# A change to a kernel

A Trainium2 kernel in raw Bass. Each change is traced through the code before it is run; then its result is given, and at the end why.

## The inputs

From the reference program:

~~~python
D_MODEL = 1024
BATCH = 1
SEQ = 1024
DEPTH = 1
MEM_LEN = 256
NORM_EPS = 1e-6
MLA_HEADS = 8
MLA_NOPE_DIM = 64
MLA_ROPE_DIM = 32
MLA_QK_DIM = MLA_NOPE_DIM + MLA_ROPE_DIM
MLA_V_DIM = 64
MLA_Q_RANK = 192
MLA_KV_RANK = 128
ROPE_BASE = 10000.0
Q_BLOCK = 128
HG_HEADS = 4
HG_KEY_DIM = 128
HG_VAL_DIM = 128
HG_CHUNK = 64
MLA_WIDTH = MLA_HEADS * MLA_V_DIM
HG_FWIDTH = HG_HEADS * HG_KEY_DIM
HG_WIDTH = HG_HEADS * HG_VAL_DIM
MIX_WIDTH = MLA_WIDTH + HG_WIDTH
IN_SIZES = (MLA_Q_RANK, MLA_KV_RANK, MLA_ROPE_DIM, HG_FWIDTH, HG_FWIDTH, HG_FWIDTH, HG_WIDTH, HG_WIDTH)
IN_WIDTH = sum(IN_SIZES)
X_HEADS = 4
X_HEAD_DIM = D_MODEL // X_HEADS
MOE_GROUPS = 8
MOE_PER_GROUP = 8
MOE_EXPERTS = MOE_GROUPS * MOE_PER_GROUP
MOE_TOP_K = 2
MOE_HIDDEN = 256
MOE_BLOCK = 128
_first_inputs = first_inputs
SSM_GROUP = 16
SSM_WIDTH = D_MODEL // 2
SSM_GROUPS = SSM_WIDTH // SSM_GROUP
SSM_STATE = 64
CONV_WIDTH = D_MODEL
CONV_K = 3
D_FF = 4 * D_MODEL
DT_MIN = 1e-3
DT_MAX = 1e-1
def setup_inputs(seed=0):
    out = dict(first_inputs(seed))
    for name, value in second_inputs(seed + 1).items():
        if name != "x":
            out[name + "_2"] = value
    return out
def setup_inputs(seed=0):
    import zlib
    import numpy as np
    out = dict(_drawn_inputs(seed))
    spreads = {}
    factors = {'norm_ffn': 8.0,
     'moe_w_group': 3.831,
     'moe_b_group': 8.0,
     'moe_w_expert': 4.103,
     'moe_b_expert': 8.0,
     'moe_w_gate': 3.809,
     'moe_w_up': 3.583,
     'moe_w_down': 3.585,
     'norm_mix_g_2': 59.373,
     'b_in_2': 59.419,
     'lam_re_2': 64.0,
     'lam_im_2': 64.0,
     'log_dt_2': 64.0,
     'ssm_b_re_2': 64.0,
     'ssm_b_im_2': 64.0,
     'ssm_c_re_2': 64.0,
     'ssm_c_im_2': 64.0,
     'ssm_d_2': 200.0,
     'w_glu_a_2': 3.276,
     'w_glu_b_2': 23.905,
     'conv_b_2': 200.0,
     'norm_mlp_g_2': 200.0,
     'norm_final_g_2': 22.885}
    for name, (base, spread) in spreads.items():
        noise = np.random.default_rng([zlib.crc32(name.encode()), seed]).standard_normal(out[name].shape)
        drawn = base * np.exp(spread * noise) if base else spread * noise
        out[name] = jnp.asarray(drawn.astype(out[name].dtype))
    for name, factor in factors.items():
        out[name] = (out[name] * factor).astype(out[name].dtype)
    return out
~~~

## The kernel

This version passes the check below. Parts that the changes do not touch are left out, as marked.

~~~python
import math
from contextlib import ExitStack
import numpy as np
import concourse.bass as bass
from concourse import mybir
P = 128
F32 = mybir.dt.float32
F32R = mybir.dt.float32r
BF16 = mybir.dt.bfloat16
I32 = mybir.dt.int32
ALU = mybir.AluOpType
ACT = mybir.ActivationFunctionType
AX = mybir.AxisListType.X
T = 1024
NT = T // P
D = 1024
KD = D // P
EPS = 1e-6
CH = 512
# ... lines 20 to 22 left out
HALF = ROPE // 2
# ... lines 24 to 27 left out
MEM = 256
XH, XD = 4, 256
G, PG, E, EH = 8, 8, 64, 256
# ... lines 31 to 33 left out
NBLK = PAIRED + OVB
# ... lines 35 to 46 left out
    def __init__(self, eng, sem, tally):
        self.eng, self.sem, self.tally = eng, sem, tally
# ... lines 49 to 54 left out
        self.nc, self.ctx, self.n, self.live, self.spent, self.held = nc, ctx, 0, [], [], []
# ... lines 56 to 60 left out
    def chain(self, name, eng):
        sem, tally = self.own[name]
        return Chain(eng, sem, tally)
    def sem(self, name):
        self.n += 1
        self.live.append(self.nc.alloc_semaphore(f"{name}_{self.n}"))
        return self.live[-1]
    def hold_sem(self, name):
        self.held.append(self.nc.alloc_semaphore(name))
        return self.held[-1]
# ... lines 71 to 73 left out
    def recycle(self, most=60):
        if len(self.live) > most:
            self.spent += self.live
            self.live = []
# ... lines 78 to 84 left out
    def keep_busy(self, bank, n):
        for _ in range(n):
            self.nc.tensor.matmul(bank[:, 0:P], self.ident[:], self.ones[:], start=True, stop=True)
def sbuf(ctx, nc, name, shape, dt=F32):
    return ctx.enter_context(nc.sbuf_tensor(name, shape, dt))
def twins(ctx, nc, name, other, shape):
    tensor = sbuf(ctx, nc, name, shape)
    return tensor, nc.alloc_sbuf_tensor_at(other, shape, F32, offset=nc.sbuf_base - 4 * math.prod(shape[1:]))
# ... lines 93 to 96 left out
    rows = a["x"][0].rearrange("(m p) d -> p m d", p=P)
# ... lines 98 to 131 left out
def norm_transpose(c, name, src, dst, gain, tiles, keep=None):
# ... lines 133 to 135 left out
        junk = sbuf(ctx, nc, f"{name}_junk", [P, D])
        ssq = sbuf(ctx, nc, f"{name}_ssq", [P, tiles])
        rstd = sbuf(ctx, nc, f"{name}_rstd", [P, tiles])
        normed = sbuf(ctx, nc, f"{name}_normed", [P, 2, D])
        ps = psum(ctx, nc, f"{name}_ps", 4)
        squared, scale_ready, row_ready, turned, evacuated = [
            c.sem(f"{name}_{x}") for x in ("squared", "scale_ready", "row_ready", "turned", "evacuated")]
        kept = [c.sem(f"{name}_kept{b}") for b in range(2)]
# ... lines 144 to 189 left out
def norm_split(c, name, src, dst, gain, tiles, room=None, loads=(), arrived=None, fetch=None,
               gain_in=None, ahead=None, first=None, stream=None, following=None, sums_of=None):
# ... lines 192 to 195 left out
    tiles = len(blocks)
    rows = lambda n: blocks[n][0][:, blocks[n][1]]
    part = lambda n, i: blocks[n][2][i][:, :, blocks[n][1] * P:(blocks[n][1] + 1) * P]
    with ExitStack() as ctx:
        ssq = sbuf(ctx, nc, f"{name}_ssq", [P, tiles])
        rstd = sbuf(ctx, nc, f"{name}_rstd", [P, tiles])
        if room is None:
            room = sbuf(ctx, nc, f"{name}_room", [P, 3 * D])[:]
        junk, normed = room[:, 2 * D:3 * D], room[:, 0:2 * D].rearrange("p (b d) -> p b d", b=2)
        ps = psum(ctx, nc, f"{name}_ps", 8)
        summed, rooted, inverted, row_ready, turned, high_ready, evacuated = [c.sem(f"{name}_{x}") for x in (
            "summed", "rooted", "inverted", "row_ready", "turned", "high_ready", "evacuated")]
# ... lines 208 to 211 left out
        sums = lambda m: ps[:, 2 * (m % 4):2 * (m % 4) + 2, :].rearrange("p b (k t) -> p (b k) t", t=P)
# ... lines 213 to 313 left out
    def __init__(self, w, rows, src, evacuate, engine, tokens=None, then=None, finish=None, after=0,
                 ready=None, tiles=None, places=None):
        self.tiles, self.places = tiles, places
        self.w, self.rows, self.evacuate, self.engine, self.then = w, rows, evacuate, engine, then
        self.src, self.nk, self.finish, self.after, self.ready = src, w.shape[1], finish, after, ready
        self.tokens = tokens or (lambda b: slice(b * P, (b + 1) * P))
class Stream:
    def __init__(self, c, ctx, name, kp=2, cuts=2, at=None):
# ... lines 322 to 332 left out
    def begin(self, sp, jobs):
        for s, (_, _, w) in enumerate(self.pieces(jobs)[:2]):
            self.load(sp, s, w)
        self.started = 2
# ... lines 337 to 339 left out
        raw, (high, _) = self.first_pieces(self.pieces(jobs)[0][2])
# ... lines 341 to 343 left out
        raw, (high, low) = self.first_pieces(self.pieces(jobs)[0][2])
        dve.wait_ge(ready, 1)
        self.c.nc.vector.tensor_tensor(low.bitcast(F32R), raw, high, ALU.subtract).then_inc(done, 1)
def project(c, name, stream, jobs, banks=8, source=None, source_at=0, side=None, following=None, fetch=None, tail=None,
            busy=(0, 0)):
# ... lines 349 to 351 left out
    n, started, before, precut = len(pieces), stream.started, list(c.arrivals), stream.precut
    tiles = [list(j.tiles or range(banks)) for j in jobs]
    places = [list(j.places or range(banks)) for j in jobs]
    multiplied = [sum(len(tiles[i]) for i, _, _ in pieces[:s]) for s in range(n + 1)]
    stream.started = stream.precut = 0
# ... lines 357 to 360 left out
        ps = psum(ctx, nc, f"{name}_ps", banks if side and side.banks else 8)
# ... lines 362 to 367 left out
        high_ready, low_ready, products = [c.sem(f"{name}_{x}") for x in ("high_ready", "low_ready", "products")]
        next_high, next_low = c.sem(f"{name}_next_high"), c.sem(f"{name}_next_low")
        emptied = {e: c.sem(f"{name}_{e}_emptied") for e in ("scalar", "vector")}
# ... lines 371 to 380 left out
        def part(s, which):
            return stream.cut[:, s % cuts, which, :, :pieces[s][2].shape[-1]]
# ... lines 383 to 524 left out
        ps = psum(ctx, nc, f"{name}_ps", 8)
        turned, high_ready, emptied = [c.sem(f"{name}_{x}") for x in ("turned", "high_ready", "emptied")]
        sums = lambda n: ps[:, n % 8].rearrange("p (k t) -> p k t", t=P)
# ... lines 528 to 551 left out
        ps = psum(ctx, nc, f"{name}_ps", 8)
        turned = c.sem(f"{name}_turned")
        out = [c.sem(f"{name}_out{e}") for e in range(2)]
        def run(eng, copy, parity):
            for n in range(parity, len(items), 2):
                eng.wait_ge(turned, n + 1)
                evacuate(n, ps[:, n % 8], copy).then_inc(out[parity], 1)
# ... lines 559 to 588 left out
        bias = sbuf(ctx, nc, f"{name}_bias", [P, n])
        total = sbuf(ctx, nc, f"{name}_total", [P, n])
        inv = sbuf(ctx, nc, f"{name}_inv", [P, n])
        scored, bias_ready, probs_ready, turned, mixed, stored = [
            c.sem(f"{name}_{x}") for x in
            ("scored", "bias_ready", "probs_ready", "turned", "mixed", "stored")]
        copied = [c.sem(f"{name}_copied{s}") for s in range(nsb)]
# ... lines 596 to 695 left out
        top, bias, total, inv = [sbuf(ctx, nc, f"{name}_{x}", [P, n]) for x in ("top", "bias", "total", "inv")]
        scored, bias_ready, probs_ready, scaled, turned, mixed, stored = [
            c.sem(f"{name}_{x}") for x in
            ("scored", "bias_ready", "probs_ready", "scaled", "turned", "mixed", "stored")]
        copied = [c.sem(f"{name}_copied{s}") for s in range(nsb)]
# ... lines 701 to 707 left out
        def due(x):
            p, e = divmod(x, 4)
            heads = [0] if x < 0 else [1] if x == 0 else [2 * p + 2] if e == 1 else [2 * p + 3] if e == 3 else []
            return x + 1 if x + 1 < n // per else None, [h for h in heads if h < MH]
# ... lines 712 to 835 left out
    meaned, rooted = c.sem(f"{name}_meaned"), c.sem(f"{name}_rooted")
# ... lines 837 to 851 left out
def wide_norm(c, name, x, junk, ssq, width, gain, store=None):
    nc = c.nc
    c.recycle()
    tiles, groups = x.shape[1], x.shape[2]
    rooted, scaled = c.sem(f"{name}_rooted"), c.sem(f"{name}_scaled")
# ... lines 857 to 887 left out
    for part in (PI_A, PI_B, PI_C):
# ... lines 889 to 892 left out
    do = c.chain("gpsimd", pool)
# ... lines 894 to 900 left out
        do(nc.gpsimd.affine_select(out=blocks(now), in_=blocks(c.ones[:]), compare_op=ALU.is_ge, fill=0.0,
                                   base=0, pattern=[[-w, P // w], [0, w]], channel_multiplier=1))
        do(nc.gpsimd.affine_select(out=blocks(now), in_=blocks(now), compare_op=ALU.is_ge, fill=0.0,
                                   base=w - 1, pattern=[[w, P // w], [0, w]], channel_multiplier=-1))
# ... lines 905 to 916 left out
        whole, mine = lies("hg_whole", [P, 2, 2, T // 2], 48), lies("hg_mine", [P, 2, T], 56)
# ... lines 918 to 920 left out
        ps = psum(ctx, nc, "hg_ps", 8)
# ... lines 922 to 925 left out
        merged, turned, copied, update, stepped, summed, evacuated = [per_slot(n) for n in (
            "merged", "turned", "copied", "update", "stepped", "summed", "evacuated")]
# ... lines 928 to 1124 left out
    def vector(self, dve, s):
        pass
    def scalar(self, act, s):
        pass
# ... lines 1129 to 1134 left out
    def gpsimd(self, pool):
        pass
# ... lines 1137 to 1145 left out
    def sums(self, m):
        ps, b = (self.tail_ps, 2 * m) if m < NT // 2 else (self.ps, 4 + 2 * (m % 2))
        return ps[:, b:b + 2].rearrange("p b (k t) -> p (b k) t", t=P)
    def part(self, m, i):
        return self.dst[i][:, :, m * P:(m + 1) * P]
# ... lines 1151 to 1200 left out
    def scalar(self, act, s):
        for m in {1: (4, 5), 2: (6,), 3: (7,)}.get(s, ()):
            self.high(act, m)
    def vector(self, dve, s):
        for m, step in {0: ((4, "scale"), (5, "scale")), 1: ((4, "low"), (6, "scale"), (5, "low"), (7, "scale")),
                        2: ((6, "low"),), 3: ((7, "low"),)}.get(s, ()):
            self.scale(dve, m) if step == "scale" else self.low(dve, m)
# ... lines 1208 to 1233 left out
    def vector(self, dve, s):
        if self.dve is None:
            self.dve = self.vector_steps(dve)
        self.turn(self.dve, s, 2.5)
    def scalar(self, act, s):
        if self.act is None:
            self.act = self.scalar_steps(act)
        self.turn(self.act, s, 1.5)
# ... lines 1242 to 1554 left out
PRODUCTS = (("A11", "B11", 0, True), ("A12", "B21", 1, True), ("S2", "T2", 0, False), ("S4", "B22", 1, True),
            ("S1", "T1", 0, False), ("S3", "T3", 1, True), ("A22", "T4", 1, False))
TAKES = ((("11", True),), (("11", False),), (("21", True),), (("12", True),), (("12", False), ("22", True)),
# ... lines 1558 to 1561 left out
USES = {name: q for q, names in enumerate(PRODUCTS) for name in names[:2]}
FINAL = ("11", "12", "22", "21")
SLOTS = {"B11": (0, 1), "T1": (0, 2), "B21": (1, 1), "T2": (2, 3), "T4": (2, 4), "B22": (3, 1), "T3": (3, 2)}
# ... lines 1565 to 1573 stand in the diff
class Beside:
    def opened(self, ps):
        pass
    def fetch(self, sp):
# ... lines 1578 to 1586 left out
    def scalar(self, act, g):
        pass
    def scalar_end(self, act):
        pass
    def vector(self, dve, g):
        pass
# ... lines 1593 to 1600 left out
    def vector_end(self, dve):
        pass
    def opening(self, pe):
        pass
    def before(self, pe, g):
# ... lines 1606 to 1608 left out
    def tensor_end(self, pe):
        pass
class Sevens:
    def __init__(self, c, name, units, slots, sums, a_ring, w_ring, beside, started=1, keep=False):
        self.c, self.nc, self.units, self.name, self.beside, self.started = c, c.nc, units, name, beside, started
        self.slots, self.sums, self.a_ring, self.w_ring = slots, sums, a_ring, w_ring
        sem = lambda n: (c.hold_sem if keep else c.sem)(f"{name}_{n}")
# ... lines 1616 to 1618 left out
        self.summed, self.products, self.added, self.copied, self.made = [sem(n) for n in (
            "summed", "products", "added", "copied", "made")]
        self.adds, self.copies = [], []
        adds = copies = 0
        for u, unit in enumerate(units):
# ... lines 1624 to 1630 stand in the diff
        return g // 14, g % 14 // 2, g % 2
    def at(self, u, q):
        return 7 * u + q
    def split(self, u, name, h):
# ... lines 1635 to 1669 left out
    def act_ready(self, eng, u, name, h):
        made = self.units[u].made
# ... lines 1672 to 1675 left out
    def high_a(self, act, g):
# ... lines 1677 to 1687 left out
    def high_w(self, act, g):
# ... lines 1689 to 1695 left out
    def low_a(self, dve, g):
# ... lines 1697 to 1702 left out
    def low_w(self, dve, g):
        u, q, h = self.piece(g)
        dve.wait_ge(self.w_high, g + 1)
        self.nc.vector.tensor_tensor(self.w_part(g, 1).bitcast(F32R), self.w_slot(PRODUCTS[q][1], h),
                                     self.w_part(g, 0), ALU.subtract).then_inc(self.w_low, 1)
    def sum(self, dve, u, name, h):
        nc, out = self.nc, self.a_sum(name, h)
        if name == "S1":
            self.act_ready(dve, u, "A22", h)
            self.act_ready(dve, u, "A21", h)
            if u:
                dve.wait_ge(self.a_low, self.split(u - 1, "S1", h))
            ins = nc.vector.tensor_tensor(out, self.a_block(u, "A22", h), self.a_block(u, "A21", h), ALU.subtract)
        elif name == "S2":
            if u:
                dve.wait_ge(self.a_low, self.split(u - 1, "S3", h))
            dve.wait_ge(self.summed, self.sum_done(u, "S1", h))
            ins = nc.vector.scalar_tensor_tensor(out, self.a_sum("S1", h), -1.0, self.a_block(u, "A11", h),
                                                 ALU.mult, ALU.subtract)
        elif name == "S4":
            dve.wait_ge(self.a_low, self.split(u, "S2", h))
            ins = nc.vector.scalar_tensor_tensor(out, self.a_block(u, "A12", h), -1.0, self.a_sum("S2", h),
                                                 ALU.mult, ALU.subtract)
        else:
            dve.wait_ge(self.a_low, self.split(u, "S4", h))
# ... lines 1728 to 1739 stand in the diff
            if first and self.units[u].free:
                self.units[u].free(eng, block)
            if first and self.units[u].made == "rows" and block == "11":
                eng.wait_ge(self.beside.rows.turned, 6)
            for tile in range(4):
                ps, at = self.ps[:, 4 * PRODUCTS[q][2] + tile], self.c_block(u, block, tile)
                eng.wait_ge(self.products, 4 * g + tile + 1)
                if mine == "scalar":
                    if len(TAKES[q]) > 1:
                        eng.wait_ge(self.added, adds + tile + 1)
                    nc.scalar.activation(at, ps, ACT.Copy, scale=-1.0 if q in NEGATIVE else 1.0).then_inc(
                        self.copied, 1)
# ... lines 1752 to 1763 stand in the diff
                    self.added, 1)
    def close(self, eng, u, q):
        for block in [b for b, first in TAKES[q] if not first]:
            for h in range(2):
                eng.wait_ge(self.added, self.adds[self.at(u, q)] + 2 * h + 2)
                self.units[u].close[1](eng, block, h).then_inc(self.made, 1)
    def bank_free(self, pe, u, q, tile):
        if q in (0, 1):
            u, q = u - 1, (4, 6)[q]
        else:
# ... lines 1774 to 1780 stand in the diff
        if n:
            pe.wait_ge(self.added, self.adds[self.at(u, q)] + 4 * (n - 1) + tile + 1)
    def multiply(self, pe, g, tile):
        u, q, h = self.piece(g)
        _, _, banks, opens = PRODUCTS[q]
# ... lines 1786 to 1795 left out
    def begin(self, sp):
        for name, slot in (("B22", 2), ("B11", 0), ("B21", 1)) if self.started else (("B11", 0), ("B22", 2), ("B21", 1)):
            for h in range(2):
                self.load(sp, 0, name, slot, h)
    def first_sums(self, pool, u):
        for name, times in (("B11", 1), ("B12", 2)):
            for h in range(2):
                self.filled(pool, u, 2, h, times)
                self.load_more(pool, u, name, 2, h)
    def added_by(self, u, q, tile):
        return self.adds[self.at(u, q)] + tile + 1
    def run(self):
        c, nc, beside = self.c, self.nc, self.beside
        units, n = self.units, 14 * len(self.units)
        with ExitStack() as ctx:
            self.ps = psum(ctx, nc, f"{self.name}_ps", 8)
            beside.opened(self.ps)
            with nc.Block() as block:
# ... lines 1814 to 1828 left out
                def _(pool):
                    c.clear()
                    for u in range(len(units)):
                        if u or not self.started:
                            self.first_sums(pool, u)
                        for name, slot, was in (("B12", 0, "B11"), ("B21", 2, "T2"), ("B12", 3, "B22")):
                            for h in range(2):
                                pool.wait_ge(self.w_low, self.split(u, was, h))
# ... lines 1837 to 1839 left out
                def _(act):
# ... lines 1841 to 1846 left out
                    for g in range(n):
                        u, q, h = self.piece(g)
                        if g + 2 < n:
                            self.high_w(act, g + 2)
                            beside.between(act, g)
                            self.high_a(act, g + 2)
                        beside.scalar(act, g)
                        if g and h == 0:
# ... lines 1855 to 1861 stand in the diff
                def _(dve):
                    for g in range(self.started, 2):
                        if not self.started:
                            self.low_a(dve, g)
                        self.low_w(dve, g)
# ... lines 1867 to 1898 left out
def mix_first(c, a, x):
    nc = c.nc
    with ExitStack() as ctx:
        s = lambda n, shape, dt=F32: sbuf(ctx, nc, n, shape, dt)
        hT, high = twins(ctx, nc, "mix_hT", "mix_high", [P, KD, T])
# ... lines 1904 to 1913 left out
        lies = lambda n, shape, kb: nc.alloc_sbuf_tensor_at(n, shape, F32, offset=home + 1024 * kb)
        with ExitStack() as hg:
# ... lines 1916 to 1921 left out
            def s(n, shape, dt=F32):
                t = nc.alloc_sbuf_tensor_at(n, shape, dt, offset=behind[0])
                behind[0] += -(-4 * math.prod(shape[1:]) // 32) * 32
                return t
# ... lines 1926 to 1950 left out
            with low_:
                stream = Stream(c, low_, "mix_w", kp=1, cuts=3)
                low_.enter_context(nc.sbuf_tensor("mix_small", [P, (behind[0] - nc.sbuf_base) // 4], F32))
# ... lines 1954 to 2005 left out
    def __init__(self, c, a, x, back, kv_jobs):
        self.c, self.a, self.x, self.back, self.kv_jobs = c, a, x, back, kv_jobs
        self.turned = MemoryTurned(c, c.memory)
        self.next_high, self.next_low = c.sem("mix_out_next_high"), c.sem("mix_out_next_low")
# ... lines 2010 to 2027 left out
    def scalar(self, act, g):
        if g == 9:
            self.turned.scalar(act, 4)
        if g == 13:
            self.turned.beside_sums(act, None, None)
    def scalar_end(self, act):
        sv = self.sevens
        act.wait_ge(sv.w_low, sv.split(0, "T1", 1))
        self.c.memory.stream.first_high(act, self.kv_jobs, self.next_high)
# ... lines 2037 to 2041 left out
    def vector_end(self, dve):
        self.c.memory.stream.first_low(dve, self.kv_jobs, self.next_high, self.next_low)
        self.c.memory.stream.precut = 1
# ... lines 2045 to 2052 left out
    def tensor_end(self, pe):
        self.turned.first_split(pe)
        self.c.keep_busy(self.turned.tail_ps[:, 0], 8)
# ... lines 2056 to 2089 left out
class MemoryTurned(Side):
    def __init__(self, c, rows):
        self.c, self.nc, self.rows = c, c.nc, rows
        self.summed, self.rooted, self.inverted, self.row_ready, self.turned, self.high_ready, self.split = [
            c.sem(f"x_mem_{n}") for n in (
                "summed", "rooted", "inverted", "row_ready", "turned", "high_ready", "split")]
    def sums(self, m):
        return self.tail_ps[:, 2 * m:2 * m + 2].rearrange("p b (k t) -> p (b k) t", t=P)
    def part(self, m, i):
        return self.rows.memT[i][:, :, m * P:(m + 1) * P]
    def scalar(self, act, s):
# ... lines 2101 to 2104 left out
        for m in range(MEM // P):
            self.nc.scalar.activation(r.junk[:], r.mem[:, m], ACT.Square,
                                      accum_out=r.ssq[:, m:m + 1]).then_inc(self.summed, 1)
# ... lines 2108 to 2123 left out
    def turn(self, pe, m):
        pe.wait_ge(self.row_ready, m + 1)
# ... lines 2126 to 2129 left out
    def beside_sums(self, act, added, before):
        for m in range(MEM // P):
            act.wait_ge(self.turned, m + 1)
            self.nc.scalar.activation(self.part(m, 0).bitcast(F32R), self.sums(m), ACT.Copy).then_inc(
                self.high_ready, 1)
    def after_sum(self, dve, b):
        if b is None:
            for m in range(MEM // P):
                dve.wait_ge(self.high_ready, m + 1)
                self.nc.vector.tensor_tensor(self.part(m, 1).bitcast(F32R), self.sums(m), self.part(m, 0),
                                             ALU.subtract).then_inc(self.split, 1)
    def last_stores(self, sp):
# ... lines 2142 to 2174 stand in the diff
            dve.wait_ge(self.rooted, m + 1)
            nc.vector.reciprocal(self.rstd[:, m:m + 1], self.rstd[:, m:m + 1]).then_inc(self.inverted, 1)
            if m >= 2:
                dve.wait_ge(self.turned, m - 1)
# ... lines 2179 to 2213 stand in the diff
        do(nc.vector.tensor_tensor(self.gain, self.gain, self.other, ALU.mult))
        for m in range(MEM // P):
            do(nc.vector.tensor_tensor(self.squares, self.keys(m), self.keys(m), ALU.mult))
            yield 1.3
# ... lines 2218 to 2249 stand in the diff
    n = XH * NT
    EARLY = {n - 10: (0, True), n - 8: (0, False), n - 6: (1, True), n - 4: (1, False)}
    place = lambda i: divmod(i, NT)
    probs, probsT = rows.probs, rows.probsT
    items = [("k", m, g) for m in range(nk) for g in range(2)] + [("q", m, g) for g in range(2) for m in range(NT)]
    with ExitStack() as ctx:
# ... lines 2256 to 2258 left out
        top, bias, total, inv = [sbuf(ctx, nc, f"{name}_{x}", [P, n]) for x in ("top", "bias", "total", "inv")]
# ... lines 2260 to 2264 left out
        mixed = [c.sem(f"{name}_mixed{d}") for d in range(2)]
        copied = [c.sem(f"{name}_copied{e}") for e in range(2)]
# ... lines 2267 to 2280 left out
        def copy_probs(eng, copy, i):
            eng.wait_ge(turned, i + 1)
            g, e = divmod(i, per)
            if g >= 2:
                eng.wait_ge(mixed[1], g - 1)
            copy(probsT[:, g % 2, :, e * P:(e + 1) * P],
                 ps_t[:, i % 2, :MEM].rearrange("p (j t) -> p j t", t=P)).then_inc(copied[i % 2], 1)
        def store(eng, copy, g, d):
            h, half = divmod(g * per, NT)
            eng.wait_ge(mixed[d], g + 1)
            copy(out[:, 2 * h + d, half * P:half * P + CH], ps_o[:, (2 * g + d) % 3]).then_inc(stored[d], 1)
        with nc.Block() as block:
# ... lines 2293 to 2298 stand in the diff
            @block.tensor
            def _(pe):
                for k, (what, m, g) in enumerate(items):
# ... lines 2302 to 2308 left out
                def scores(i):
                    h, m = place(i)
                    if i == 0:
                        for e in range(2):
                            pe.wait_ge(taken_in[e], len(items) // 2)
# ... lines 2314 to 2379 left out
            def _(act):
# ... lines 2381 to 2390 left out
                for i in range(n + per + 2):
# ... lines 2392 to 2397 left out
                    if i in EARLY:
# ... lines 2399 to 2401 left out
                        (following.high_w if w else following.high_a)(act, g)
def cross_first(c, a, x):
    nc = c.nc
    kv_cols = 2 * XH * XD
    rows, base = c.memory, nc.sbuf_base
    with ExitStack() as ctx:
# ... lines 2408 to 2417 stand in the diff
        gain, other = s("x_gain", [P, 2]), s("x_other", [P, 2])
        ssq, q_ssq = s("x_ssq", [P, MEM // P, XH]), s("x_q_ssq", [P, XH, NT])
        def job(src, dst, i, w, engine):
            copy = (lambda o, t: nc.scalar.activation(o, t, ACT.Copy)) if engine == "scalar" else (
# ... lines 2422 to 2428 stand in the diff
        def fetch(sp):
# ... lines 2430 to 2457 stand in the diff
        sv = self.sevens
        if g == 11:
            for m in range(NT // 2):
                act.wait_ge(sv.added, sv.added_by(0, 4, m))
                self.first_rows.root(act, m, sv.sums[1].rearrange("p a b -> p (a b)")[:, 0:D])
    def scalar_end(self, act):
        sv, rows = self.sevens, self.first_rows
        for m in range(NT // 2, rows.ROOTED):
            act.wait_ge(sv.added, sv.added_by(0, 6, m - NT // 2))
            rows.root(act, m, sv.sums[1].rearrange("p a b -> p (a b)")[:, 0:D])
# ... lines 2468 to 2471 left out
class FirstRows:
    ROOTED, SCALED = 6, 3
    def __init__(self, c, a, x, base):
# ... lines 2475 to 2505 left out
def router(c, a, x, gain, w1, w2, slot_tok, slot_row, oend, weights, xn, early, following):
    nc, ahead_rows = c.nc, c.first_rows
    c.recycle(0)
    NE = G + E
    down = 4 * 2 * (EH // P) * D
    over_weights = lambda name, shape, back: nc.alloc_sbuf_tensor_at(name, shape, F32, offset=nc.sbuf_base - back)
    hT = over_weights("ffn_hT", [P, KD, T], 3 * down + 4 * KD * T)
# ... lines 2513 to 2517 left out
    BUF = 7
# ... lines 2519 to 2785 left out
    def __init__(self, c, name, sem, xn, slot_tok, depth, rows, itok):
        self.nc, self.xn, self.slot_tok, self.depth, self.rows, self.itok = c.nc, xn, slot_tok, depth, rows, itok
        self.gathered = [sem(f"{name}_gathered{b}") for b in range(depth)]
        self.cleared, self.indexed, self.gathers = [sem(f"{name}_{x}") for x in ("cleared", "indexed", "gathers")]
        self.rows_turned = None
# ... lines 2791 to 2935 left out
    def __init__(self, c, a, xn, y, gain, slot_tok, slot_row, weights, gathers, oend, ov_expert, ov_count):
        self.c, self.nc, self.oend, self.ov_expert, self.ov_count = c, c.nc, oend, ov_expert, ov_count
        self.make = lambda base, banks: ExpertSteps(
            c, None, "moe", a, xn, y, gain, slot_tok, slot_row, BUFS, 1, 2, 3, weights, gathers, None, base, banks)
# ... lines 2940 to 3001 left out
def moe_first(c, a, x):
    nc = c.nc
    xn = nc.dram_tensor("ffn_rows", [T, D], F32).ap()
# ... lines 3005 to 3227 left out
    def vector(self, dve, s):
        if self.dve is None:
            self.dve = self.vector_steps(dve)
        self.turn(self.dve, s, 100.0)
    def scalar(self, act, s):
        if self.act is None:
            self.act = self.scalar_steps(act)
        self.turn(self.act, s, 100.0)
# ... lines 3236 to 3239 left out
    def sums(self, n):
        return self.ps[:, n % 4].rearrange("p (k t) -> p k t", t=P)
# ... lines 3242 to 3286 left out
    def vector(self, dve, s):
        if self.dve is None:
            self.dve = self.vector_steps(dve)
        self.turn(self.dve, s, 5.0)
# ... lines 3291 to 3358 left out
    def scalar_end(self, act):
        sv = self.sevens
        act.wait_ge(sv.a_low, sv.split(2, "S3", 1))
        self.stream.first_high(act, self.jobs, self.next_high)
# ... lines 3363 to 3370 left out
    def tensor_end(self, pe):
        sv = self.sevens
        pe.wait_ge(sv.added, sv.added_by(2, 4, 7))
        self.c.keep_busy(sv.ps[:, 0], 12)
# ... lines 3375 to 3383 left out
    def __init__(self, spaces):
        self.x = spaces
        self.dve = self.act = None
# ... lines 3387 to 3391 left out
    def scalar(self, act, s):
        if self.act is None:
            self.act = self.scalar_steps(act)
        self.turn(self.act, s, 100.0)
# ... lines 3396 to 3491 left out
class Recurrence(Side):
    banks, per = 4, 4
    TURN_B, RESPOND, TURN_U, DRIVE, LOCAL, OUT = 0, 8, 16, 24, 32, 40
    DECAYS = 21
    AT = {TURN_B: 4, RESPOND: 6, TURN_U: 10, DRIVE: 12, LOCAL: 17, OUT: 29}
    def __init__(self, spaces, parameters):
        self.x, self.parameters = spaces, parameters
        self.dve = self.act = self.pe = self.sp = None
        self.spent = 0.0
# ... lines 3501 to 3511 left out
    def scalar(self, act, s):
        if self.act is None:
            self.act = self.scalar_steps(act)
        self.turn(self.act, s, 100.0)
# ... lines 3516 to 3668 left out
    def gpsimd(self, pool):
        x, nc = self.x, self.x.nc
        pool.wait_ge(x.made, self.DRIVE + 8)
        nc.gpsimd.memset(x.toe, 0.0).then_inc(x.toe_zero, 1)
# ... lines 3673 to 3759 left out
def mix_second(c, a, x):
# ... lines 3761 to 3764 left out
    with ExitStack() as ctx:
# ... lines 3766 to 3770 left out
        residual = nc.dram_tensor("residual", [P, NT * D], F32).ap()
# ... lines 3772 to 3776 left out
        with ExitStack() as early:
# ... lines 3778 to 3809 left out
            input_job = [Job(columns(w_in[:, 0:SW], 0), True, pair, lambda b, ps: v.tensor_tensor(
# ... lines 3811 to 3915 left out
    def sums(self, m):
        b = 4 * (m // 4) + 2 * (m % 2)
        return self.ps[:, b:b + 2].rearrange("p b (k t) -> p (b k) t", t=P)
# ... lines 3919 to 3922 left out
    def __init__(self, sevens, at, jobs_before, closing):
        self.sevens, self.at, self.before, self.closing = sevens, at, jobs_before, closing
# ... lines 3925 to 3929 left out
    def gpsimd(self, pool):
        self.sevens.first_sums(pool, 0)
# ... lines 3932 to 3945 left out
    def __init__(self, c, unit, gate, mixed, kept_gate, gate_back):
        self.nc, self.unit, self.gate, self.mixed, self.kept_gate, self.back = c.nc, unit, gate, mixed, kept_gate, gate_back
        self.closed = c.sem("last_block_closed")
# ... lines 3949 to 3959 left out
    def __init__(self, rows, final, units, fetch):
        self.rows, self.final, self.fetch, self.last = rows, final, fetch, 14 * (units - 1)
# ... lines 3962 to 3983 left out
    def scalar_end(self, act):
        sv = self.sevens
        self.final.roots(act, range(NT // 2, NT), sv.added, sv.added_by(self.last // 14, 6, 0) - 1 - NT // 2)
    def vector(self, dve, g):
        for m in {10: (0, 1), 11: (2,), 14: (4, 5)}.get(g, ()):
            self.rows.scale(dve, m)
# ... lines 3990 to 4001 left out
    def vector_end(self, dve):
        for m in range(NT // 2, NT):
            self.final.scale(dve, m)
# ... lines 4005 to 4013 left out
def out_and_mlp(c, a, x, t1, residual, moved, base):
# ... lines 4015 to 4033 left out
    for j in range(DFF // T):
        at = slice(j * T, (j + 1) * T)
        units += [Unit(normed, a["w_ff1_2"][0, :, at].rearrange("(k p) n -> p k n", p=P), hidden, True, "rows",
                       close=("vector", square)),
                  Unit(hidden, a["w_ff2_2"][0, at].rearrange("(k p) n -> p k n", p=P), x, False, "hidden")]
    room = normed[:].rearrange("p k t -> p (k t)")
    final = FinalNorm(c, a, x, room[:, 0:D], room[:, D:2 * D], fin_ssq, fin_rstd)
    back = residual.rearrange("p (m d) -> p m d", d=D)
    def fetch(sp):
# ... lines 4043 to 4050 left out
class FinalNorm:
    def __init__(self, c, a, x, gain, junk, ssq, rstd):
# ... lines 4053 to 4089 left out
def program(nc, a, out, stages=("mix", "cross", "moe", "mix2")):
    with ExitStack() as ctx:
        c = Core(nc, ctx)
# ... lines 4093 to 4098 stand in the diff
        c.shares = [sbuf(ctx, nc, f"moe_w{k + 1}", [P, NT]) for k in range(2)]
        c.results = nc.dram_tensor("expert_results", [2 * T, D], F32).ap()
        c.memory = MemoryRows(c, a)
# ... lines 4102 to 4119 left out
~~~

## The check

Each version is built for the chip and then run in the instruction-level simulator with its race detector on. The run must end, and the outputs must be finite and agree with the reference within bounds. A version can fail by a data race, a semaphore race, a deadlock, NaN or inf, wrong values, a read of memory that it has not written, or a refusal by the build. The simulator fills memory that was never written with NaN and refuses most reads of bytes that still belong to an earlier tile. The race detector takes semaphore waits and drains, with what follows from them, as order. Queue order serves between TensorE's matmuls and transposes, except in the row-tile case below; on another engine it does not order a compute instruction's write after an earlier compute instruction's read, whatever the distance. It also counts as data races, when nothing orders them, two engines on one PSUM bank and 32-partition quadrant, reads included; two matmuls from different row tiles of one tiling mode into one bank and quadrant; and two Pool instructions in which different Q7 cores both read or both write the same 16 partitions, the cores being counted from each operand's start partition. A wait on an engine's compute instruction covers its earlier compute instructions. Most reads of SBUF or PSUM bytes last written under another tensor's name are refused, padding included.

## Change 1, to the kernel above

~~~diff
--- before.py
+++ after.py
@@ -1565,9 +1565,10 @@
 MORE = (1, 0, 3, 1)
 RING = 3
 class Unit:
-    def __init__(self, act, w, dst, up, made=None, back=None, close=None, free=None):
+    def __init__(self, act, w, dst, up, made=None, back=None, close=None, free=None, fresh=None):
         self.act, self.w, self.dst, self.up, self.made, self.back = act, w, dst, up, made, back
         self.close, self.free = close or (None, None), free
+        self.fresh = up if fresh is None else fresh
     def half(self, block, h):
         i, j = int(block[0]) - 1, int(block[1]) - 1
         return slice(4 * j + 2 * h, 4 * j + 2 * h + 2), slice(i * CH, (i + 1) * CH)
@@ -1624,7 +1625,7 @@
             for q, takes in enumerate(TAKES):
                 self.adds.append(adds)
                 self.copies.append(copies)
-                n_copies = sum(first and unit.up for _, first in takes)
+                n_copies = sum(first and unit.fresh for _, first in takes)
                 copies += 4 * n_copies
                 adds += 4 * (len(takes) - n_copies)
     def piece(self, g):
@@ -1728,12 +1729,12 @@
             ins = nc.vector.tensor_tensor(out, self.a_block(u, "A11", h), self.a_block(u, "A21", h), ALU.subtract)
         ins.then_inc(self.summed, 1)
     def take(self, eng, u, q, mine):
-        nc, up = self.nc, self.units[u].up
+        nc, fresh = self.nc, self.units[u].fresh
         adds, copies = self.adds[self.at(u, q)], self.copies[self.at(u, q)]
         g = 14 * u + 2 * q + 1
         back = self.units[u].back
         for block, first in TAKES[q]:
-            if (first and up) != (mine == "scalar"):
+            if (first and fresh) != (mine == "scalar"):
                 continue
             if back and first:
                 eng.wait_ge(back[block], 16)
@@ -1752,12 +1753,12 @@
                     continue
                 if not first:
                     before = [n for n, t in enumerate(TAKES) if (block, True) in t][0]
-                    if up:
+                    if fresh:
                         eng.wait_ge(self.copied, self.copies[self.at(u, before)] + tile + 1)
                     else:
                         k = [b for b, f in TAKES[before]].index(block)
                         eng.wait_ge(self.added, self.adds[self.at(u, before)] + 4 * k + tile + 1)
-                elif not up and u >= 2:
+                elif not fresh and u >= 2:
                     last = [n for n, t in enumerate(TAKES) if (block, False) in t][0]
                     eng.wait_ge(self.added, self.adds[self.at(u - 2, last)] + tile + 1)
                 nc.vector.tensor_tensor(at, at, ps, ALU.subtract if q in NEGATIVE else ALU.add).then_inc(
@@ -1774,7 +1775,7 @@
             q = (0, 1, 0, 1, 2, 3, 5)[q]
         if u < 0:
             return
-        copies = [b for b, first in TAKES[q] if first and self.units[u].up]
+        copies = [b for b, first in TAKES[q] if first and self.units[u].fresh]
         if copies:
             pe.wait_ge(self.copied, self.copies[self.at(u, q)] + tile + 1)
         n = len(TAKES[q]) - len(copies)
@@ -1855,7 +1856,7 @@
                             was, q_was, _ = self.piece(g - 1)
                             if units[was].close[0] == "scalar":
                                 self.close(act, was, q_was)
-                        if h and units[u].up:
+                        if h and units[u].fresh:
                             self.take(act, u, q, "scalar")
                     beside.scalar_end(act)
                 @block.vector
@@ -2142,33 +2143,46 @@
         pass
 class RowsNorm(Side):
     banks = 6
-    def __init__(self, c, x, dst, gain, room, ssq, rstd, small_in):
+    def __init__(self, c, x, dst, gain, room, ssq, rstd, small_in, kept):
+        self.kept, self.x_kept, self.sevens = kept, [c.sem(f"x_rows{j}_kept") for j in range(4)], None
         self.c, self.x, self.dst, self.gain, self.ssq, self.rstd = c, x, dst, gain, ssq, rstd
         self.small_in = small_in
         self.junk, self.normed = room[:, 2 * D:3 * D], room[:, 0:2 * D].rearrange("p (b d) -> p b d", b=2)
-        self.summed, self.rooted, self.inverted, self.row_ready, self.turned, self.high_ready, self.split = [
-            c.hold_sem(f"x_rows_{n}") for n in (
-                "summed", "rooted", "inverted", "row_ready", "turned", "high_ready", "split")]
+        self.summed, self.rooted, self.inverted, self.row_ready, self.turned, self.copied = [
+            c.hold_sem(f"x_rows_{n}") for n in ("summed", "rooted", "inverted", "row_ready", "turned", "copied")]
     def sync(self, sp, s):
+        if s in range(4):
+            sp.dma_start(self.kept[:, 2 * s:2 * s + 2], self.x[:, 2 * s:2 * s + 2]).then_inc(self.x_kept[s], 16)
+        if s == 5:
+            sp.wait_ge(self.x_kept[0], 16)
+            sp.wait_ge(self.row_ready, 2)
+            self.sevens.begin(sp)
         if s is None:
             sp.wait_ge(*self.small_in)
+    def gpsimd(self, pool):
+        self.sevens.first_sums(pool, 0)
     def due(self, s, lag):
         return [m for m in range(NT) if 1 + 7 * m // 4 + lag == s]
     def sums(self, m):
         return self.ps[:, 2 * (m % 3):2 * (m % 3) + 2].rearrange("p b (k t) -> p (b k) t", t=P)
-    def part(self, m, i):
-        return self.dst[i][:, :, m * P:(m + 1) * P]
     def scalar(self, act, s):
         nc = self.c.nc
         for m in self.due(s, 1):
             act.wait_ge(self.turned, m + 1)
-            nc.scalar.activation(self.part(m, 0).bitcast(F32R), self.sums(m), ACT.Copy).then_inc(self.high_ready, 1)
+            nc.scalar.activation(self.dst[:, :, m * P:(m + 1) * P], self.sums(m), ACT.Copy).then_inc(self.copied, 1)
         for m in self.due(s, -1):
             nc.scalar.activation(self.junk, self.x[:, m], ACT.Square,
                                  accum_out=self.ssq[:, m:m + 1]).then_inc(self.summed, 1)
             act.wait_ge(self.summed, m + 1)
             nc.scalar.activation(self.rstd[:, m:m + 1], self.ssq[:, m:m + 1], ACT.Sqrt, bias=self.c.eps[:, 0:1],
                                  scale=1.0 / D).then_inc(self.rooted, 1)
+        if s is None:
+            act.wait_ge(self.row_ready, NT)
+            for kept in self.x_kept[1:]:
+                act.wait_ge(kept, 16)
+            act.wait_ge(self.copied, NT // 2)
+            self.sevens.high_w(act, 0)
+            self.sevens.high_a(act, 0)
     def vector(self, dve, s):
         nc = self.c.nc
         for m in self.due(s, -1):
@@ -2179,35 +2193,57 @@
             dve.wait_ge(self.inverted, m + 1)
             nc.vector.scalar_tensor_tensor(self.normed[:, m % 2], self.x[:, m], self.rstd[:, m:m + 1], self.gain,
                                            ALU.mult, ALU.mult).then_inc(self.row_ready, 1)
-        for m in self.due(s, 1):
-            dve.wait_ge(self.high_ready, m + 1)
-            nc.vector.tensor_tensor(self.part(m, 1).bitcast(F32R), self.sums(m), self.part(m, 0),
-                                    ALU.subtract).then_inc(self.split, 1)
+        if s is None:
+            self.sevens.low_w(dve, 0)
+            self.sevens.low_a(dve, 0)
     def tensor(self, pe, s):
         nc = self.c.nc
         for m in self.due(s, 0):
             pe.wait_ge(self.row_ready, m + 1)
             if m >= 3:
-                pe.wait_ge(self.split, m - 2)
+                pe.wait_ge(self.copied, m - 2)
             for k in range(KD):
                 ins = nc.tensor.transpose(self.sums(m)[:, k], self.normed[:, m % 2, k * P:(k + 1) * P], self.c.ident[:])
             ins.then_inc(self.turned, 1)
-class KeyNorm(Side):
+class KeyNorm(Beside):
     def __init__(self, c, kv, q, ssq, q_ssq, squares, junk, gain, other):
         self.c, self.kv, self.q, self.ssq, self.q_ssq, self.gain, self.other = c, kv, q, ssq, q_ssq, gain, other
         self.squares, self.junk = squares, junk
         self.dve = self.act = None
+        self.steps, self.squared = Side(), 0
         self.summed, self.rooted, self.q_summed = [c.hold_sem(f"x_k_{n}") for n in ("summed", "rooted", "q_summed")]
     def keys(self, m):
         return self.kv[:, m, 0:XH * XD].rearrange("p (h d) -> p h d", d=XD)
-    def vector(self, dve, s):
+    def vector(self, dve, g):
         if self.dve is None:
             self.dve = self.vector_steps(dve)
-        self.turn(self.dve, s, 2.5)
-    def scalar(self, act, s):
-        if self.act is None:
-            self.act = self.scalar_steps(act)
-        self.turn(self.act, s, 4.0)
+        if g:
+            self.steps.turn(self.dve, g, 1.3)
+    def vector_end(self, dve):
+        self.steps.turn(self.dve, None, 0.0)
+    def scalar(self, act, g):
+        if g == 6:
+            act.wait_ge(self.summed, MEM // P)
+            self.c.nc.scalar.activation(self.ssq, self.ssq, ACT.Sqrt, bias=self.c.eps[:, 0:1],
+                                        scale=1.0 / XD).then_inc(self.rooted, 1)
+        for block, q, k, at in (("11", 1, 0, 4), ("12", 4, 0, 10), ("22", 5, 0, 12)):
+            for half in range(2):
+                if g == at + half:
+                    self.squares_of(act, block, q, 4 * k, (2 * half, 2 * half + 1))
+    def scalar_end(self, act):
+        self.squares_of(act, "21", 6, 0, range(4))
+    def squares_of(self, act, block, q, before, tiles):
+        i, j = int(block[0]) - 1, int(block[1]) - 1
+        for tile in tiles:
+            act.wait_ge(self.sevens.added, self.sevens.added_by(0, q, before + tile))
+            for h in (2 * j, 2 * j + 1):
+                m = 4 * i + tile
+                self.c.nc.scalar.activation(self.junk[:, self.squared % 2], self.q[:, m, h * XD:(h + 1) * XD],
+                                            ACT.Square, accum_out=self.q_ssq[:, h, m:m + 1]).then_inc(
+                                                self.q_summed, 1)
+                if self.squared:
+                    act.wait_ge(self.q_summed, self.squared)
+                self.squared += 1
     def vector_steps(self, dve):
         nc = self.c.nc
         do = self.c.chain("vector", dve)
@@ -2218,32 +2254,19 @@
             nc.vector.tensor_reduce(self.ssq[:, m], self.squares, AX, ALU.add).then_inc(self.summed, 1)
             dve.wait_ge(self.summed, m + 1)
             yield 1.1
+        while self.steps.piece < 8:
+            yield None
         dve.wait_ge(self.rooted, 1)
         do(nc.vector.reciprocal(self.ssq, self.ssq))
         for m in range(MEM // P):
             do(nc.vector.tensor_tensor(self.keys(m), self.keys(m), self.ssq[:, m].unsqueeze(2).to_broadcast(
                 [P, XH, XD]), ALU.mult))
             yield 1.3
-    def scalar_steps(self, act):
-        nc = self.c.nc
-        while self.piece < 2:
-            yield None
-        act.wait_ge(self.summed, MEM // P)
-        nc.scalar.activation(self.ssq, self.ssq, ACT.Sqrt, bias=self.c.eps[:, 0:1],
-                             scale=1.0 / XD).then_inc(self.rooted, 1)
-        yield 1.0
-        do = self.c.chain("scalar", act)
-        for h in range(XH):
-            while self.piece < 4 * (h // 2 + 1):
-                yield None
-            for m in range(NT):
-                act.wait_ge(self.emptied["vector"], NT * (h // 2) + m + 1)
-                ins = nc.scalar.activation(self.junk[:, (NT * h + m) % 2], self.q[:, m, h * XD:(h + 1) * XD],
-                                           ACT.Square, accum_out=self.q_ssq[:, h, m:m + 1])
-                ins.then_inc(self.q_summed, 1)
-                if NT * h + m:
-                    act.wait_ge(self.q_summed, NT * h + m)
-                yield 0.65
+    def tensor_end(self, pe):
+        sv = self.sevens
+        pe.wait_ge(sv.added, sv.added_by(0, 4, 3))
+        pe.wait_ge(sv.copied, sv.copies[sv.at(0, 4)] + 4)
+        self.c.keep_busy(sv.ps[:, 0], 14)
 def memory_attention(c, name, q, kv, kT, qT, gain, q_ssq, out, rows, following):
     nc = c.nc
     nk, per = MEM // P, CH // P
@@ -2293,6 +2316,7 @@
             @block.sync
             def _(sp):
                 following.begin(sp)
+                following.beside.rows_back(sp)
             @block.gpsimd
             def _(pool):
                 following.first_sums(pool, 0)
@@ -2408,10 +2432,9 @@
         s = lambda n, shape, dt=F32: sbuf(ctx, nc, n, shape, dt)
         kT = s("x_kT", [P, XH * 2, MEM])
         kv = s("x_kv", [P, MEM // P, kv_cols])
-        hT, high = twins(ctx, nc, "x_hT", "x_high", [P, KD, T])
-        low = s("x_low", [P, KD, T])
+        hT = s("x_hT", [P, KD, T])
+        s("x_q_room", [P, KD, T])
         q = s("x_q", [P, NT, XH * XD])
-        pair = (high, low)
         memT, stream = rows.memT, rows.stream
         assert nc.sbuf_base == rows.stream_at
         s("x_stream_place", [P, 6 * stream.kp * CH])
@@ -2422,7 +2445,6 @@
                 lambda o, t: nc.vector.tensor_copy(o, t))
             return Job(columns(w, i), True, src, lambda b, ps: copy(dst[:, b, i * CH:(i + 1) * CH], ps), engine)
         kv_jobs = [job(memT, kv, i, a["x_w_kv"][0], "scalar") for i in range(kv_cols // CH)]
-        q_jobs = [job(pair, q, i, a["x_w_q"][0], "vector") for i in range(D // CH)]
         small_in = c.hold_sem("x_gains_in")
         small = [(t[:], a[w][0].rearrange("(j p) -> p j", p=P)) for t, w in ((gain, "x_q_norm"), (other, "x_k_norm"))]
         room = q[:].rearrange("p m d -> p (m d)")[:, 0:3 * D]
@@ -2430,28 +2452,44 @@
             with nc.allow_non_contiguous_dma("small parameters"):
                 for t, src in small:
                     sp.dma_start(t, src).then_inc(small_in, 16)
-        project(c, "x_kv_up", stream, kv_jobs, banks=MEM // P, following=q_jobs, fetch=fetch,
-                side=RowsNorm(c, x, pair, rows.gains[:, 1], room, s("x_rows_ssq", [P, NT]), s("x_rows_rstd", [P, NT]),
-                              (small_in, 16 * len(small))))
+        c.recycle(0)
+        kept = nc.dram_tensor("x_kept", [P, NT, D], F32).ap()
+        rows_norm = RowsNorm(c, x, hT, rows.gains[:, 1], room, s("x_rows_ssq", [P, NT]), s("x_rows_rstd", [P, NT]),
+                             (small_in, 16 * len(small)), kept)
         norms = KeyNorm(c, kv, q, ssq[:], q_ssq[:], kT[:].rearrange("p (a b) t -> p a (b t)", a=XH)[:, :, 0:XD],
                         rows.gains[:, :, 0:XD], gain[:], other[:])
-        project(c, "x_q_up", stream, q_jobs, side=norms, busy=(0, 14))
+        lies = lambda n, shape, kb, at=base: nc.alloc_sbuf_tensor_at(n, shape, F32, offset=at + 1024 * kb)
+        slots = [lies(f"xq_raw{i}", [P, 4, CH], kb, base if i else c.x_at) for i, kb in enumerate((0, 80, 145, 120))]
+        sums = [lies(f"xq_sum{i}", [P, 4, CH], 128 + 8 * i) for i in range(2)]
+        a_ring, w_ring = lies("xq_a_ring", [P, RING, 2, 2, CH], 8, c.x_at), lies("xq_w_ring", [P, RING, 2, 2, CH], 56)
+        queries = Unit(hT, a["x_w_q"][0].rearrange("(k p) n -> p k n", p=P), q, False, fresh=True)
+        rows_norm.sevens = norms.sevens = Sevens(c, "x_q", [queries], slots, sums, a_ring, w_ring, norms)
+        project(c, "x_kv_up", stream, kv_jobs, banks=MEM // P, fetch=fetch, side=rows_norm)
+        norms.sevens.run()
         c.recycle(0)
         mixed = nc.alloc_sbuf_tensor_at("x_mixed", [P, KD, T], F32, offset=base + 4 * (XH * 2 * MEM + MEM // P * kv_cols))
-        sevens = cross_out(c, a, x, mixed, base)
+        sevens = cross_out(c, a, x, mixed, base, kept)
         memory_attention(c, "x_attn", q, kv, kT, hT, gain, q_ssq[:], mixed, rows, sevens)
         sevens.beside.first_rows = c.first_rows = FirstRows(c, a, x, base)
         sevens.run()
-def cross_out(c, a, x, mixed, base):
+def cross_out(c, a, x, mixed, base, kept):
     lies = lambda n, shape, kb: c.nc.alloc_sbuf_tensor_at(n, shape, F32, offset=base + 1024 * kb)
     slots = [lies(f"xo_raw{i}", [P, 4, CH], 56 + 8 * i) for i in range(4)]
     sums = [lies(f"xo_sum{i}", [P, 4, CH], 156 + 8 * i) for i in range(2)]
     a_ring, w_ring = lies("xo_a_ring", [P, RING, 2, 2, CH], 88), lies("xo_w_ring", [P, RING, 2, 2, CH], 120)
-    unit = Unit(mixed, a["x_w_o"][0].rearrange("(k p) n -> p k n", p=P), x, False)
-    beside = RowsBeside()
+    back = {block: c.sem(f"x_block{block}_back") for block in ("11", "21", "12", "22")}
+    unit = Unit(mixed, a["x_w_o"][0].rearrange("(k p) n -> p k n", p=P), x, False, back=back)
+    beside = RowsBeside(x, kept, back)
     beside.sevens = Sevens(c, "x_out", [unit], slots, sums, a_ring, w_ring, beside, 2)
     return beside.sevens
 class RowsBeside(Beside):
+    def __init__(self, x, kept, back):
+        self.x, self.kept, self.back = x, kept, back
+    def rows_back(self, sp):
+        for block, sem in self.back.items():
+            i, j = int(block[0]) - 1, int(block[1]) - 1
+            at = (slice(None), slice(i * NT // 2, (i + 1) * NT // 2), slice(j * CH, (j + 1) * CH))
+            sp.dma_start(self.x[at], self.kept[at]).then_inc(sem, 16)
     def sync(self, sp):
         self.first_rows.last_stores(sp)
     def scalar(self, act, g):
@@ -4093,6 +4131,7 @@
         c.out, c.stored = out, c.hold_sem("result_stored")
         c.relay = c.hold_sem("s5_parameters_laid_out")
         c.relaid = nc.dram_tensor("s5_laid_out", [P, S5_RAW + 8 * P + 9 * KD], F32).ap()
+        c.x_at = -(-nc.sbuf_base // 32) * 32
         x, c.x_cut = twins(ctx, nc, "x", "x_cut", [P, NT, D])
         c.ident, c.ones, c.before, c.row = [sbuf(ctx, nc, n, [P, P]) for n in ("ident", "ones", "before", "row")]
         c.col, c.eps = [sbuf(ctx, nc, n, [P, 1]) for n in ("col", "eps")]
~~~

### Trace

1. Hunks in order.
- `Unit` gains `fresh` (default `up`). `n_copies`, `take`, `bank_free` and the ACT loop test `fresh` instead of `up`.
- `RowsNorm`: transposes go once to `hT`; x is sent to DRAM `kept`; `begin`, `first_sums` and piece 0's split run here. Semaphores: `x_kept[0..3]`, `copied`.
- `KeyNorm` becomes a `Beside`, following `added` instead of `emptied`.
- Attention's sync queue gains `rows_back`.
- `cross_first`: `hT`, `x_q_room`, then slots, sums and rings placed by address; a Sevens replaces the q projection.
- `cross_out`/`RowsBeside`: `back` semaphores. `program`: `c.x_at`.

2. Counts for the query unit (`up=False`, `fresh=True`). Printed TAKES are q0 11 first, q1 11 second, q2 21 first, q3 12 first, q4 12 second with 22 first. Copies before q0..q4 are 0, 4, 4, 8, 12, and 16 afterwards. Adds before q1 are 0 and before q4 are 4. At q4, DVE's add takes `added` to 5..8; ACT waits `adds + tile + 1`, the same 5..8, before copying the bank, so the two do not share a bank at once. `bank_free` counts one copy and one add there, so PE waits for both. The fresh first write is an ACT copy, so unwritten `q` bytes are never added to. This closes. The tail of TAKES is left out. The products (S3·T3 opens bank group 1, A22·T4 adds to it) and `FINAL` agree with q5 finishing 22 and q6 finishing 21, as `KeyNorm` assumes.

3. Addresses, KiB from `base`: kT 0-8, kv 8-24, hT 24-56, room 56-88, q 88-120, as before, since `twins` reserved only one 32 KiB place. The `stream_at` assert holds if it held before. New: w_ring is 3·2·2·512·4 B = 24 KiB, 56-80; slot 1 80-88; slot 3 120-128; sums 128-144; slot 2 145-153. In x: slot 0 0-8 (rows 0,1, at 4 KiB a row), a_ring 8-32 (rows 2..7), ending where x ends. RowsNorm's junk and normed use q at 88-100, touching neither ring nor slot 1.

4. Is slot 2 free when `begin` writes it inside the kv project? If `kp` is 2, the stream place ends at 144, and the small tensors need about 288 bytes, below 145. The `MemoryRows` placement and project's own allocations are left out, so this closes only on the printed lines. Slot 3 and the sums lie in the stream place, but `begin` loads only slots 2, 0 and 1; the rest are written in `run`, after the project's block.

5. Can slot 0 overwrite x rows 0,1 while they are read? Sync waits `x_kept[0]` for 16, the full DMA count by the Trainium skill's DMA page, and `row_ready` 2. DVE's row instruction follows `inverted`, which follows `rooted`, which follows ACT's wait on `summed`; so ACT's Square reads are covered. Closed.

6. Can a_ring overwrite rows 2..7? ACT at `s is None` waits `row_ready` 8, `x_kept[1..3]` at 16 and `copied` 4 before `high_a(act, 0)`. Piece 0 is A11: tokens 0..511, row tiles 0..3, exactly four copies. DVE's `low_w` waits `w_high`; `low_a`'s body is left out, but it must read the high part. Tiles 4..7 of hT are copied by step 1+7·7//4+1 = 14 on ACT, before the end of the block. Closed.

7. Does sync hang at step 5? Row 1 is due at step 2, and its chain needs nothing loaded at step 5 or later. Whether `side.sync` is called for every integer step from 0 is left out; skipping steps 0 and 1 would starve `x_kept`. This is a risk, not a finding.

8. RowsNorm's PSUM: tile m uses banks 2(m%3), +1. PE waits `copied` m-2 for m≥3, so tile 3 waits for tile 0's copy. The removed `split` wait protected DVE's PSUM read, which is gone too. ACT is the only reader, so the replacement is complete. The copy shapes are [P, 8, 128] on both sides.

9. Start of `run`: `started` is 1, so `begin` and `first_sums` are not repeated for u=0. DVE runs `low_w` for g=1; `low_a` for g=1 would stand in left-out lines. RowsNorm did w and a for piece 0 only, in agreement with range(1, 2). Semaphores come from `c.sem` after `c.recycle(0)`, before the project. With 4 kept, the Sevens' and the project's own, the live count should stay below 60, so an ordinary recycle would not take them. Whether the memory stream's semaphores are held is left out; an early `recycle(0)` would hurt if they were not.

10. `KeyNorm` on ACT: block 11 at g=4,5 waits added 1..4, which DVE takes after g=3; 12 at g=10,11 waits q4, taken at g=9; 22 at g=12,13 follows q5, taken at g=11; 21 comes in `scalar_end`. Each square is behind its producing DVE add, which itself waited on ACT's copy. ACT issues `high_w`/`high_a` for g+2 before `beside.scalar`, so PE and DVE can reach the takes awaited. No cycle.

11. The junk slot alternates: after instruction k ACT waits `q_summed` ≥ k, so instruction k-1 is done before k+1 reuses its slot. The total is 8·4 = 32 squares. Heads 2j, 2j+1 fall in columns j·512, and m = 4i + tile matches the token half. The junk is `rows.gains`, whose last reader, RowsNorm, has ended.

12. DVE steps: the two key squares and their sums cost 4.8 against a 1.3 budget per step, so `summed` 2 should come before g=6, where ACT needs it, and DVE needs `rooted` only from step 8. Does DVE need ACT's g=6 earlier? At g=5 it needs at most high 7, issued by ACT at g=5. Closed. `Side.turn` is left out; the old generator also read `piece` beside `turn`, and a fresh `Side` needs it to be set there.

13. `keep_busy` writes bank 0. PE waits added 8 and copied 12+4 = 16, the last readers of group 0 (q5 and q6 use group 1). KeyNorm reads no PSUM. Closed.

14. Return of x: the `kept` writes are awaited by sync and ACT, and a block ends before `rows_back`. Ring and slot readers ended in `run`. Four DMAs cover 2×2 blocks of rows and columns, so every byte is again written under x's name. DVE's first take waits `back[block]` 16; second takes follow the first through `added`; FirstRows reads after `added`. `back` is made after the second `recycle(0)`.

15. Numerically, the query projection gains the seven-product method with the same high/low split already used for the output projections, and x returns exactly by DMA in fp32. No precision loss of another kind is visible.

16. No printed line yields a fault. The riskiest access is a_ring over x, closed by `for kept in self.x_kept[1:]` with `row_ready` NT. What remains is hidden: sync step numbering, the stream's semaphores, and what lies at 145-153. The forecast is a pass.

Verdict before the run: it passes the check (chance of passing: 75 in 100).

### Result

The version passed the check. It also gave the right result on a Trainium2 chip.

## Why change 1 passed

A near version read memory that it had not written, or went out of bounds:

~~~text
RuntimeError: Attempt to read data for sbuf tensor eps (id: 13) accessed memory that's potentially conflicting with
  - xq_a_ring_7636 (line 2461, 
~~~

From that version to this one:

~~~diff
--- before.py
+++ after.py
@@ -2459,8 +2459,8 @@
         norms = KeyNorm(c, kv, q, ssq[:], q_ssq[:], kT[:].rearrange("p (a b) t -> p a (b t)", a=XH)[:, :, 0:XD],
                         rows.gains[:, :, 0:XD], gain[:], other[:])
-        lies = lambda n, shape, kb: nc.alloc_sbuf_tensor_at(n, shape, F32, offset=base + 1024 * kb)
-        slots = [lies(f"xq_raw{i}", [P, 4, CH], kb) for i, kb in enumerate((-32, 80, 145, 120))]
+        lies = lambda n, shape, kb, at=base: nc.alloc_sbuf_tensor_at(n, shape, F32, offset=at + 1024 * kb)
+        slots = [lies(f"xq_raw{i}", [P, 4, CH], kb, base if i else c.x_at) for i, kb in enumerate((0, 80, 145, 120))]
         sums = [lies(f"xq_sum{i}", [P, 4, CH], 128 + 8 * i) for i in range(2)]
-        a_ring, w_ring = lies("xq_a_ring", [P, RING, 2, 2, CH], -24), lies("xq_w_ring", [P, RING, 2, 2, CH], 56)
+        a_ring, w_ring = lies("xq_a_ring", [P, RING, 2, 2, CH], 8, c.x_at), lies("xq_w_ring", [P, RING, 2, 2, CH], 56)
         queries = Unit(hT, a["x_w_q"][0].rearrange("(k p) n -> p k n", p=P), q, False, fresh=True)
         rows_norm.sevens = norms.sevens = Sevens(c, "x_q", [queries], slots, sums, a_ring, w_ring, norms)
@@ -4132,4 +4132,5 @@
         c.relay = c.hold_sem("s5_parameters_laid_out")
         c.relaid = nc.dram_tensor("s5_laid_out", [P, S5_RAW + 8 * P + 9 * KD], F32).ap()
+        c.x_at = -(-nc.sbuf_base // 32) * 32
         x, c.x_cut = twins(ctx, nc, "x", "x_cut", [P, NT, D])
         c.ident, c.ones, c.before, c.row = [sbuf(ctx, nc, n, [P, P]) for n in ("ident", "ones", "before", "row")]
~~~

The easiest break is placement. Slot 0 (8 KiB) and the query ring (3·2·2·512·4 B = 24 KiB) borrow the 32 KiB of `x`, but `x` does not end at `base`. `program` allocates `ident`, `ones`, `before` and `row` (2 KiB together), then `col`, `eps` and `shares`, and builds `c.memory`, before `cross_first` takes `base`.

The near version put the ring at `base` - 24 KiB and slot 0 at `base` - 32 KiB. Its message says a read of `eps` met bytes potentially conflicting with `xq_a_ring`, so `eps` lies within the 24 KiB below `base`. The read is likely a later Sqrt using `c.eps[:, 0:1]` as bias; the message does not name the instruction. The rule, from the check and the message: most reads of bytes last written under another tensor's name are refused.

`c.x_at = -(-nc.sbuf_base // 32) * 32`, taken just before `twins` allocates `x`, anchors slot 0 at 0-8 KiB and the ring at 8-32 KiB, inside `x`.

That memory also has to be dead and later restored. The `row_ready` and `x_kept` waits guard the overwrite. `rows_back` rewrites all four blocks under the name `x`, and the first takes wait on `back[block]`. The pass agrees with these waits; no run removes them.

The trace in hindsight. The forecast was right. Steps 5, 6 and 14 decided it: rows saved and read before the overwrite, then returned under `x`. Step 3 gave the right extent, "ending where x ends", but took `c.x_at` as the start of `x` without setting it against `base` and the constants between, which is the near version's fault. Step 16 named the right access but closed it by waits only, not by its address. Steps 4, 7, 9 and 12 rested on left-out lines or a guess: the space at 145-153 KiB, sync steps from 0, the live count below 60, `Side.turn`. The pass shows that none of these doubts fails the check.

To carry over. When scratch is placed by raw address over a tensor that is out of use, check the anchor against that tensor's own start and list everything allocated between it and the base used. Then check that its old readers are waited for and, if it is read again, its contents first rewritten under its own name.
